# A change to a kernel

A Trainium2 kernel in raw Bass. Each change is traced through the code before it is run; then its result is given, and at the end why.

## The inputs

From the reference program:

~~~python
D_MODEL = 1024
BATCH = 1
SEQ = 256
DEPTH = 2
HEAD_DIM = 64
SB_HEADS = 8
DIFF_HEADS = 4
SB_WIDTH = SB_HEADS * HEAD_DIM
DIFF_QK_WIDTH = DIFF_HEADS * 2 * HEAD_DIM
DIFF_VDIM = 2 * HEAD_DIM
DIFF_WIDTH = DIFF_HEADS * DIFF_VDIM
MIX_WIDTH = SB_WIDTH + DIFF_WIDTH
QKV_WIDTH = 3 * SB_WIDTH + 2 * DIFF_QK_WIDTH + DIFF_WIDTH
SPLITS = [SB_WIDTH, 2 * SB_WIDTH, 3 * SB_WIDTH,
          3 * SB_WIDTH + DIFF_QK_WIDTH, 3 * SB_WIDTH + 2 * DIFF_QK_WIDTH]
Q_BLOCK = 128
N_BUCKETS = 32
MAX_DISTANCE = 128
D_FF_DENSE = 2816
N_EXPERTS = 8
TOP_K = 2
D_FF_EXPERT = 3584
MOE_BLOCK = 128
N_DENSE = (DEPTH + 1) // 2
N_MOE = DEPTH // 2
NORM_EPS = 1e-6
kernel_name = "hybrid_stickbreak_diffattn_moe"
_drawn_inputs = setup_inputs
def setup_inputs(seed: int = 0) -> dict:
    key = jax.random.key(seed)
    ks = jax.random.split(key, 24)
    f32 = jnp.float32
    nrm = lambda k, shape, s: jax.random.normal(k, shape, f32) * s
    gain = lambda k, shape: 1.0 + 0.02 * jax.random.normal(k, shape, f32)
    return {
        "x": jax.random.normal(ks[0], (BATCH, SEQ, D_MODEL), f32),
        "w_in": nrm(ks[1], (DEPTH, D_MODEL, QKV_WIDTH), D_MODEL ** -0.5),
        "w_out": nrm(ks[2], (DEPTH, MIX_WIDTH, D_MODEL), MIX_WIDTH ** -0.5),
        "attn_norm": gain(ks[3], (DEPTH, D_MODEL)),
        "ffn_norm": gain(ks[4], (DEPTH, D_MODEL)),
        "sb_out_norm": gain(ks[5], (DEPTH, HEAD_DIM)),
        "diff_subln": gain(ks[6], (DEPTH, DIFF_VDIM)),
        "lambda_q1": nrm(ks[7], (DEPTH, HEAD_DIM), 0.1),
        "lambda_k1": nrm(ks[8], (DEPTH, HEAD_DIM), 0.1),
        "lambda_q2": nrm(ks[9], (DEPTH, HEAD_DIM), 0.1),
        "lambda_k2": nrm(ks[10], (DEPTH, HEAD_DIM), 0.1),
        "rel_bias": nrm(ks[11], (N_BUCKETS, DIFF_HEADS), 0.5),
        "dense_w_gate": nrm(ks[12], (N_DENSE, D_MODEL, D_FF_DENSE), D_MODEL ** -0.5),
        "dense_w_up": nrm(ks[13], (N_DENSE, D_MODEL, D_FF_DENSE), D_MODEL ** -0.5),
        "dense_w_down": nrm(ks[14], (N_DENSE, D_FF_DENSE, D_MODEL), D_FF_DENSE ** -0.5),
        "router_w": nrm(ks[15], (N_MOE, D_MODEL, N_EXPERTS), D_MODEL ** -0.5),
        "expert_w_gate": nrm(ks[16], (N_MOE, N_EXPERTS, D_MODEL, D_FF_EXPERT), D_MODEL ** -0.5),
        "expert_w_up": nrm(ks[17], (N_MOE, N_EXPERTS, D_MODEL, D_FF_EXPERT), D_MODEL ** -0.5),
        "expert_w_down": nrm(ks[18], (N_MOE, N_EXPERTS, D_FF_EXPERT, D_MODEL), D_FF_EXPERT ** -0.5),
        "final_norm": gain(ks[19], (D_MODEL,)),
    }
def setup_inputs(seed=0):
    import zlib
    import numpy as np
    out = dict(_drawn_inputs(seed))
    spreads = {}
    factors = {'lambda_q2': 3.016, 'final_norm': 2.843}
    for name, (base, spread) in spreads.items():
        noise = np.random.default_rng([zlib.crc32(name.encode()), seed]).standard_normal(out[name].shape)
        drawn = base * np.exp(spread * noise) if base else spread * noise
        out[name] = __import__('jax').numpy.asarray(drawn.astype(out[name].dtype))
    for name, factor in factors.items():
        out[name] = (out[name] * factor).astype(out[name].dtype)
    return out
~~~

## The kernel

This version passes the check below. Parts that the changes do not touch are left out, as marked.

~~~python
from contextlib import ExitStack
import math
import numpy as np
import concourse.bass as bass
from concourse import mybir
F32 = mybir.dt.float32
F32R = mybir.dt.float32r
BF16 = mybir.dt.bfloat16
I32 = mybir.dt.int32
ALU = mybir.AluOpType
ACT = mybir.ActivationFunctionType
AX = mybir.AxisListType
P = 128
D = 1024
S = 256
TT = S // P
KT = D // P
# ... lines 18 to 21 left out
FD = 2816
# ... lines 23 to 25 left out
CH = 512
# ... lines 27 to 32 left out
D_FULL = FD // CH
D_REST = FD - D_FULL * CH
FT = FD // P
E_CH = FE // CH
PROJ = 12
QK_PIECES = 8
WOUT = 4
DENSE_GU = 4 * D_FULL + 2
# ... lines 41 to 54 left out
C_ID, C_NTRI, C_NONE, C_TRIS, C_ONE, C_IOTA = (P * i for i in range(6))
# ... lines 56 to 92 left out
def build(nc, x, w_in, w_out, attn_norm, ffn_norm, sb_out_norm, diff_subln, lambda_q1, lambda_k1,
          lambda_q2, lambda_k2, rel_bias, dense_w_gate, dense_w_up, dense_w_down, router_w,
          expert_w_gate, expert_w_up, expert_w_down, final_norm, consts, out):
    with ExitStack() as ctx:
        def sb(name, shape, dt=F32, stack=ctx):
            return stack.enter_context(nc.sbuf_tensor(name, shape, dt))
        def sem(name):
            return ctx.enter_context(nc.semaphore(name))
# ... lines 101 to 106 left out
        hn = sb("hn", [P, TT, D])
# ... lines 108 to 114 left out
        row_ss, row_ln, row_rstd, row_fine, row_var, row_tmp = (
            sb(n, [P, TT]) for n in ("row_ss", "row_ln", "row_rstd", "row_fine", "row_var", "row_tmp"))
        head_ss, head_ln, head_rstd, head_fine, head_var, head_tmp = (
            sb(n, [P, 16]) for n in ("head_ss", "head_ln", "head_rstd", "head_fine", "head_var", "head_tmp"))
        nlam = sb("nlam", [P, DEPTH])
        bias = sb("bias", [P, DF_HEADS, S])
        ps = ctx.enter_context(nc.psum_tensor("ps", [P, 8, 512], F32))
        until_experts = ExitStack()
        aT_hi = sb("aT_hi", [P, KT, S], F32R, until_experts)
        aT_lo = sb("aT_lo", [P, KT, S], F32R, until_experts)
        with ExitStack() as phase:
            def sp_(name, shape, dt=F32):
                return sb(name, shape, dt, phase)
            qk_sb = sp_("qk_sb", [P, 8, S])
            qk_df = sp_("qk_df", [P, 8, S])
# ... lines 130 to 133 left out
            sq_df = hn[:, :, 0:HALF]
            spl = sp_("spl", [P, 2, 2, ZW])
            zb = hn[:].rearrange("p t (i c k) -> p (t i) c k", i=2, c=2)
# ... lines 137 to 144 left out
            with ExitStack() as early:
                lam_in = sb("lam_in", [P, 4, DEPTH, HD], F32, early)
                lam_pr = sb("lam_pr", [P, 2, DEPTH, HD], F32, early)
                lam_s = sb("lam_s", [P, 2, DEPTH], F32, early)
                lam_e = sb("lam_e", [P, 2, DEPTH], F32, early)
                lam_d = sb("lam_d", [P, DEPTH], F32, early)
                bkt = sb("bkt", [N_BUCKETS + 1, 384 + DF_HEADS], F32, early)
                vrow = sb("vrow", [DF_HEADS, 384], F32, early)
                flip = sb("flip", [P, P], F32, early)
                norm_rows = sb("norm_rows", [2 * DEPTH * KT, P], F32, early)
                head_rows = sb("head_rows", [2 * DEPTH, P], F32, early)
                diag = sb("diag", [P, TT, P], F32, early)
                rB = sb("rB", [P, S], F32, early)
            att = sp_("att", [P, PAIRS, 2, ZW])
        with ExitStack() as phase:
# ... lines 160 to 165 stand in the diff
                return sb(name, shape, dt, phase)
            xe_hi = se("xe_hi", [P, KT, P], F32R)
            xe_lo = se("xe_lo", [P, KT, P], F32R)
            y_of = se("y_of", [P, 2, TT, D])
            ye_hi = se("ye_hi", [P, D], F32R)
            with ExitStack() as router:
                rT = sb("rT", [P, KT, S], F32, router)
# ... lines 173 to 179 left out
            sil = se("sil", [P, 2, CH])
            hid = se("hid", [P, 2, CH])
# ... lines 182 to 220 left out
        ident = cst[:, C_ID:C_ID + P]
        neg_tri = cst[:, C_NTRI:C_NTRI + P]
        neg_one = cst[:, C_NONE:C_NONE + P]
        ones = cst[:, C_ONE:C_ONE + P]
        iota = cst[:, C_IOTA:C_IOTA + P]
        raw_in = [sem(f"raw_in{i}") for i in range(RAW)]
        hi_ready, lo_ready, piece_used = sem("hi_ready"), sem("lo_ready"), sem("piece_used")
# ... lines 228 to 235 left out
        r_done, diag_done, rB_spread, rB_saved = (sem(n) for n in ("r_done", "diag_done", "rB_spread", "rB_saved"))
        xg_done, rows_scaled, rw_ready = sem("xg_done"), sem("rows_scaled"), sem("rw_ready")
        x_c0 = [sem("x_c0_0"), sem("x_c0_1")]
        x_done, tile0_done = [sem("x_done0"), sem("x_done1")], sem("tile0_done")
# ... lines 240 to 244 left out
        t_done, t_hi, t_lo = sem("t_done"), sem("t_hi"), sem("t_lo")
        q_df_saved, k_df_saved, q_sb_saved, k_sb_saved, v_sb_saved = (
            sem(n) for n in ("q_df_saved", "k_df_saved", "q_sb_saved", "k_sb_saved", "v_sb_saved"))
        z_done, absz_done, ln_done, sp_done, spm_done, tri_done, a_done, am_done, pv_done = (
            sem(n) for n in ("z_done", "absz_done", "ln_done", "sp_done", "spm_done", "tri_done", "a_done", "am_done", "pv_done"))
        z0_done, zd0_done, v_df_saved = sem("z0_done"), sem("zd0_done"), sem("v_df_saved")
        sbo_saved = sem("sbo_saved")
        zd_done, mx_done, e_done, w_done, wt_done, wt_saved, pvd_done = (
            sem(n) for n in ("zd_done", "mx_done", "e_done", "w_done", "wt_done", "wt_saved", "pvd_done"))
# ... lines 254 to 261 stand in the diff
        esilu_done, ehid_done, et_done, eh_hi, eh_lo = (
            sem(n) for n in ("esilu_done", "ehid_done", "et_done", "eh_hi", "eh_lo"))
        y_first, y_hi, y_lo = sem("y_first"), sem("y_hi"), sem("y_lo")
        v0_done, out0_done = sem("v0_done"), sem("out0_done")
        sc_done = [sem("sc_done0"), sem("sc_done1")]
        hot_t, hot_saved, hot_ready, last_hot = (sem(n) for n in ("hot_t", "hot_saved", "hot_ready", "last_hot"))
# ... lines 268 to 281 left out
        def halves(view, col):
            return [view[:, 4 * h:4 * h + 4, col:col + CH] for h in range(2)]
        sources = []
        for l in range(DEPTH):
            for u in UNITS:
                sources += halves(win_v[l], u * CH)
            per_unit = [halves(wout_v[l], u * CH) for u in range(WOUT // 2)]
            sources += [unit[h] for h in (1, 0) for unit in per_unit]
            if l == 0:
                for n in range(D_FULL):
                    sources += halves(gate_v, n * CH) + halves(up_v, n * CH)
                sources += [gate_v[:, :, D_FULL * CH:FD], up_v[:, :, D_FULL * CH:FD]]
# ... lines 294 to 306 left out
        ROUNDS = PER_BLOCK // RAW
        def landed(n, b=None):
            return 16 * (n // RAW + 1) if b is None else b * (16 * ROUNDS) + 16 * (n // RAW + 1)
        def nth(n, b=None):
            return n if b is None else b * PER_BLOCK + n
        def place(n):
# ... lines 313 to 321 stand in the diff
            act.wait_ge(raw_in[n % RAW], landed(n, b))
            if n >= SPL:
                act.wait_ge(piece_used, nth(n - SPL + 1, b))
            first = PIECE // 2 if b is None and n == 0 else 0
            nc.scalar.activation(half_of(w_hi, n, first), raw[:, n % RAW, first:PIECE], ACT.Copy).then_inc(hi_ready, 1)
        def split_lo(dve, n, b=None):
            dve.wait_ge(hi_ready, nth(n + 1, b))
            nc.vector.tensor_tensor(half_of(w_lo, n), raw[:, n % RAW, :],
                                    half_of(w_hi, n).bitcast(F32), ALU.subtract).then_inc(lo_ready, 1)
        def x_slot(m, k):
            return (k + KT // 2) % KT if m == 1 else k
        block = ctx.enter_context(nc.Block())
        @block.sync
        def _(sp):
# ... lines 336 to 392 left out
            sp.dma_start(out[0, 0:P, :], hn[:, 0, :]).then_inc(out_sent, 16)
            sp.wait_ge(out_sent, 16 * TT)
        @block.gpsimd
        def _(pool):
            pool.dma_start(norm_rows[DEPTH * KT:2 * DEPTH * KT, :], ffn_norm.rearrange("l (k p) -> (l k) p", p=P)).then_inc(ffn_rows_in, 16)
# ... lines 398 to 400 left out
            pool.dma_start(bias_up, bass.AP(scratch.tensor, 0, [[1, P], [384, DF_HEADS], [1, S]])).then_inc(bias_in, 16)
# ... lines 402 to 431 left out
            for i in range(2):
                for t in range(TT):
                    pool.indirect_dma_start(x_rows, bass.IndirectOffsetOnAxis(ap=dest_i[:, i, t:t + 1], axis=0),
                                            hn[:, t, :], None).then_inc(x_sent, 16)
# ... lines 436 to 448 left out
        def _(pe):
            def add(o, stationary, moving, start=False, stop=False):
                return pe.matmul(o, stationary, moving, start=start, stop=stop, skip_group_check=True)
            def keep_running(count, bank):
                for i in range(count):
                    pe.matmul(ps[:, bank, 0:P], ident, ident, start=True, stop=True, skip_group_check=True)
            def high(n, b=None):
                pe.wait_ge(hi_ready, nth(n + 1, b))
                return half_of(w_hi, n)
# ... lines 458 to 464 stand in the diff
                    return w[:, k * CH + ct * P:k * CH + ct * P + P]
                hi = half_of(w_hi, n)
                if n == 0:
                    pe.wait_ge(first_half, 1)
                for k in range(4):
                    if n > 0 and k == 0 or n == 0 and k == 2:
# ... lines 471 to 488 stand in the diff
                for t in tiles:
                    o, at = ps[:, bank + t, :], slice(t * P, t * P + P)
                    for k in range(4):
                        add(o, aT_hi[:, 4 * half + k, at], hi[:, k * CH:k * CH + CH], start=(half == opens and k == 0))
                    for k in range(4):
                        add(o, aT_lo[:, 4 * half + k, at], hi[:, k * CH:k * CH + CH])
                    lo = low(n)
                    for k in range(4):
                        last = add(o, aT_hi[:, 4 * half + k, at], lo[:, k * CH:k * CH + CH], stop=(half != opens and k == 3))
                    if ends and t == 0:
                        last.then_inc(tile0_done, 1)
                if t == TT - 1:
                    last.then_inc(piece_used, 1)
            def turn_rows(pairs):
                for t in range(TT):
                    for i, j in enumerate(pairs):
                        for q in range(2):
                            last = pe.transpose(ps[:, 6 + i, (2 * q + t) * P:(2 * q + t) * P + P],
                                                hn[:, t, (2 * j + q) * P:(2 * j + q) * P + P], ident)
                        if t == TT - 1:
                            last.then_inc(t_done, 1)
            def turn_x(m, pairs, bank=6, tiles=range(TT)):
                for t in tiles:
                    if m == 0:
                        pe.wait_ge(x_in[t], 16)
                    elif pairs == (0, 1):
                        pe.wait_ge(x_c0[t], m)
                    else:
                        pe.wait_ge(x_done[t], m)
                    for i, j in enumerate(pairs):
                        for q in range(2):
                            last = pe.transpose(ps[:, bank + i, (2 * q + t) * P:(2 * q + t) * P + P],
                                                xs[:, t, (2 * j + q) * P:(2 * j + q) * P + P], ident)
                        if t == TT - 1:
                            last.then_inc(t_done, 1)
            pe.wait_ge(ident_in, 16)
            turn_x(0, (0, 1, 2, 3), 4)
            pe.wait_ge(norms_in, 16)
            pe.wait_ge(ffn_rows_in, 16)
            pe.transpose(ps[:, 3, 0:2 * DEPTH * KT], norm_rows[:], ident[0:2 * DEPTH * KT, 0:2 * DEPTH * KT]).then_inc(gT_turned, 1)
            keep_running(5, 0)
            for l in range(DEPTH):
                n0 = LAYER1 * l
                def turn_second():
                    turn_x(2 * l, (2, 3))
# ... lines 534 to 549 left out
                def add_stays(g):
                    pe.wait_ge(spm_done, PAIRS * l + g + 1)
                    for m in range(2):
                        bank = ps[:, (2, 4)[g % 2] + m, :]
                        pe.matmul(bank[:, 0:ZW], neg_tri, spl[:, g % 2, m, :], start=False, stop=False, skip_group_check=True)
                        last = pe.matmul(bank[:, P:S], neg_one, spl[:, g % 2, m, S:ZW], start=False, stop=True,
                                         skip_group_check=True)
# ... lines 557 to 571 left out
                def scores(h):
                    if h >= 1:
                        pe.wait_ge(mx_done, STEPS * l + 2 * h)
                    for t in range(TT):
                        for c in range(2):
                            q = qk_df[HD * c:HD * c + HD, h, t * P:t * P + P]
                            k = qk_df[HD * c:HD * c + HD, 4 + h, 0:P * (t + 1)]
                            last = pe.matmul(ps[:, 4 + c, S * t:S * t + P * (t + 1)], q, k, start=True, stop=True,
                                             skip_group_check=True)
# ... lines 581 to 590 left out
                def df_values():
                    pe.wait_ge(wt_saved, STEPS * (l + 1))
                    for j in range(STEPS):
                        h, t = j // 2, j % 2
                        c = slice(2 * HD * h, 2 * HD * h + 2 * HD)
                        for kb in range(t + 1):
                            at = P * (t + kb)
# ... lines 598 to 600 left out
                for half in range(2):
                    if l == 0 and half == 0:
                        pe.wait_ge(t_hi, 2)
                    else:
                        pe.wait_ge(t_lo, 12 * l + 2 + 2 * half)
# ... lines 606 to 614 left out
                pe.matmul(ps[:, 6, 0:S], ones, diag[:].rearrange("p t k -> p (t k)"), start=True, stop=True,
                          skip_group_check=True).then_inc(rB_spread, 1)
# ... lines 617 to 619 left out
                if l == 0:
                    pe.wait_ge(small_in, 16 * 3)
                    pe.transpose(ps[:, 5, 0:2 * DEPTH], head_rows[:], ident[0:2 * DEPTH, 0:2 * DEPTH]).then_inc(gC_turned, 1)
# ... lines 623 to 649 left out
                rows_of(8, 0, tiles=(1,))
                for j in range(4, 6):
                    turn_weights(j)
                rows_of(9, 0, tiles=(0,))
                add_stays(0)
                rows_of(9, 0, tiles=(1,))
# ... lines 656 to 660 left out
                rows_of(10, 0, tiles=(0,))
                z_pair(2)
                pe.wait_ge(v_df_saved, TT * l + 2)
                rows_of(10, 0, tiles=(1,))
                df_values()
                add_stays(1)
                rows_of(11, 0, tiles=(0,))
                add_stays(2)
                z_pair(3)
                rows_of(11, 0, tiles=(1,))
# ... lines 671 to 678 left out
                def w_out(i, tiles=range(TT), ends=False):
                    rows_out(n0 + PROJ + i, 2 + 2 * (i % 2), 1 - i // 2, ends, 1, tiles)
                pe.wait_ge(t_lo, 12 * l + 6)
# ... lines 682 to 686 left out
                pe.wait_ge(sb_rows, TT * (l + 1))
                turn_rows((0, 1))
                w_out(1, (1,))
                pe.wait_ge(t_lo, 12 * l + 8)
                w_out(2, ends=True)
                w_out(3, (0,), ends=True)
# ... lines 693 to 740 stand in the diff
                            for f in range(2):
                                add(ps[:, 2 * c + t, :], rows[:, 2 * i + f, at], hi[:, f * D + c * CH:f * D + c * CH + CH],
                                    start=(first and f == 0))
                    def down_lo(i, c, t):
                        lo, at = low(PROJ + WOUT + DENSE_GU + i), slice(t * P, t * P + P)
                        for f in range(2):
                            last = add(ps[:, 2 * c + t, :], hT_hi[:, 2 * i + f, at], lo[:, f * D + c * CH:f * D + c * CH + CH],
                                       stop=(i == DENSE_DN - 1 and f == 1))
# ... lines 749 to 756 stand in the diff
                        for c in range(2):
                            for t in range(TT):
                                last = down_lo(i, c, t)
                        last.then_inc(piece_used, 1)
                    pe.wait_ge(hT_lo_done, D_FULL + 1)
                    for c in range(2):
                        for t in range(TT):
                            if (c, t) == (1, 1):
                                turn_x(2, (0, 1))
                            down_hi(DENSE_DN - 2, c, t)
                            last = down_lo(DENSE_DN - 2, c, t)
                            if (c, t) == (1, 1):
                                last.then_inc(piece_used, 1)
# ... lines 770 to 773 left out
                            elif c == 0:
                                last.then_inc(c0_done, 1)
                            else:
                                last.then_inc(piece_used, 1)
            def logits(k):
                for t in range(TT):
                    last = pe.matmul(ps[:, 0, t * NE:t * NE + NE], rT[:, k, t * P:t * P + P], rw[:, k, :],
                                     start=(t == 0 and k == 0), stop=(k == KT - 1), skip_group_check=True)
                return last
            pe.wait_ge(rT_done, 2)
            turn_x(2 * DEPTH - 1, (2, 3), tiles=(0,))
# ... lines 785 to 787 left out
            turn_x(2 * DEPTH - 1, (2, 3), tiles=(1,))
# ... lines 789 to 798 left out
            pe.matmul(ps[:, 6, 0:NE], counts[:, 0, :], chosen[:, 0, :], start=True, stop=True, skip_group_check=True)
            pe.matmul(ps[:, 6, NE:2 * NE], counts[:, 0, :], chosen[:, 1, :], start=True, stop=False, skip_group_check=True)
            pe.matmul(ps[:, 6, NE:2 * NE], counts[:, 1, :], chosen[:, 0, :], start=False, stop=True, skip_group_check=True)
            pe.matmul(ps[:, 6, 2 * NE:3 * NE], counts[:, 1, :], chosen[:, 0, :], start=True, stop=False, skip_group_check=True)
            pe.matmul(ps[:, 6, 2 * NE:3 * NE], counts[:, 1, :], chosen[:, 1, :], start=False, stop=True,
                      skip_group_check=True).then_inc(pos_done, 1)
# ... lines 805 to 826 left out
            def expert_block(b, first, last_block=False):
                def expert_in(kind, c, half):
                    n = MOE0 + AT[(kind, c, half)]
                    hi = high(n, b)
# ... lines 831 to 837 left out
                    lo = low(n, b)
                    for k in range(4):
                        last = add(o, xe_hi[:, 4 * half + k, :], lo[:, k * CH:k * CH + CH], stop=(half == 1 and k == 3))
                    last.then_inc(piece_used, 1)
# ... lines 842 to 846 left out
                def expert_down(c, half):
                    n = MOE0 + AT[("down", c, half)]
                    hi = high(n, b)
# ... lines 850 to 858 left out
                    lo = low(n, b)
# ... lines 860 to 863 left out
                    last.then_inc(piece_used, 1)
                def down_by_columns(c):
                    pe.wait_ge(eh_lo, b * E_CH + c + 1)
                    for o in range(2):
                        for half in range(2):
                            n = MOE0 + AT[("down", c, half)]
                            hi = high(n, b)
# ... lines 871 to 873 left out
                            lo = low(n, b)
# ... lines 875 to 877 left out
                            if o == 1:
                                last.then_inc(piece_used, 1)
# ... lines 880 to 919 left out
        def _(act):
            act.dma_start(cst[:, C_ID:C_ID + P], consts[:, C_ID:C_ID + P]).then_inc(ident_in, 16)
            act.dma_start(norm_rows[0:DEPTH * KT, :], attn_norm.rearrange("l (k p) -> (l k) p", p=P)).then_inc(norms_in, 16)
            steps = [0]
            def link(ins):
                steps[0] += 1
                ins.then_inc(act_chain, 1)
                act.wait_ge(act_chain, steps[0])
            def copy(dst, src, scale=1.0):
                return nc.scalar.activation(dst, src, ACT.Copy, scale=scale)
            def both(banks):
                return banks.rearrange("p a s -> p (a s)")
# ... lines 932 to 947 left out
            def turned(r, pairs, scale, bank=6, place=0):
                for i, j in enumerate(pairs):
                    act.wait_ge(t_done, 4 * r + place + i + 1)
                    copy(both(aT_hi[:, 2 * j:2 * j + 2, :]), ps[:, bank + i, :], scale).then_inc(t_hi, 1)
            def turned_x(r, pairs, bank=6):
                m, l = 2 * (r // 3) + r % 3 // 2, r // 3
                for i, j in enumerate(pairs):
# ... lines 955 to 958 left out
                    last.then_inc(t_hi, 1)
            def router_rows(pairs):
                for i, j in enumerate(pairs):
                    act.wait_ge(t_done, 4 * 5 + j + 1)
                    copy(both(rT[:, 2 * j:2 * j + 2, :]), ps[:, 6 + i, :]).then_inc(rT_done, 1)
            nc.scalar.preload_act_table_set("natural_log_exp_and_others")
            for l in range(DEPTH):
# ... lines 966 to 996 left out
                def keep_turned(j):
                    act.wait_ge(wt_done, STEPS * l + j + 1)
                    h, t = j // 2, j % 2
                    copy(wT[:, h, P * t:P * t + P * (t + 1)], ps[:, 6 + t, 0:P * (t + 1)]).then_inc(wt_saved, 1)
                split_hi(act, n0 + 3)
                act.wait_ge(piece_used, n0 + 2)
                copy(both(qk_df[:, 0:4, :]), both(ps[:, 0:2, :]), HD ** -0.5).then_inc(q_df_saved, 1)
# ... lines 1004 to 1020 left out
                split_hi(act, n0 + 10)
# ... lines 1022 to 1026 left out
                split_hi(act, n0 + 11)
# ... lines 1028 to 1030 left out
                split_hi(act, n0 + 12)
# ... lines 1032 to 1035 left out
                split_hi(act, n0 + 13)
# ... lines 1037 to 1043 left out
                act.wait_ge(piece_used, n0 + 12)
                act.wait_ge(r_done, 2 * l + 1)
                for t in range(TT):
                    copy(v_sb[:, t, :], ps[:, t, :], row_fine[:, t:t + 1]).then_inc(v_sb_saved, 1)
                act.wait_ge(gC_saved, 1)
                turned(3 * l + 1, (2, 3), gC[:, 1, l:l + 1])
                split_hi(act, n0 + 14)
                weights(3)
                act.wait_ge(pv_done, PAIRS * (l + 1))
                nc.scalar.activation(sq_sb, both(ps[:, 0:2, :]), ACT.Square).then_inc(ss_done, 1)
                act.wait_ge(head_sums, 2 * l + 2)
                inverse_root(head_rstd[:], head_ln[:], head_ss[:], HD).then_inc(head_rstd_done, 1)
                split_hi(act, n0 + 15)
                turned(3 * l + 1, (0, 1), gC[:, 0, l:l + 1], place=2)
                split_hi(act, n0 + 16)
                split_hi(act, n0 + 17)
                if l == 0:
                    turned_x(2, (0, 1))
                    row_norms(1)
                    turned_x(2, (2, 3))
                    split_hi(act, n0 + 18)
# ... lines 1065 to 1095 stand in the diff
                        split_hi(act, i)
                    nc.scalar.preload_act_table_set("natural_log_exp_and_others")
            junk = [tile[:].rearrange("p a n -> p (a n)") for tile in (sil, hid)]
            router_rows((0, 1))
            square_rows(3, 0, junk[0])
            router_rows((2,))
            square_rows(3, 1, junk[1])
            row_root(3)
            split_hi(act, MOE0 + 2)
            act.wait_ge(gap_done, 1)
            nc.scalar.activation(ed[:], dm[:], ACT.Exp).then_inc(ge_done, 1)
            nc.scalar.preload_act_table(ACT.Silu)
            def scale_rows():
                act.wait_ge(ga_done, 2)
                act.wait_ge(r_done, 4)
                for t in range(TT):
                    copy(hn[:, t, :], hn[:, t, :], row_fine[:, t:t + 1]).then_inc(rows_scaled, 1)
            def gathered(count):
                for j in range(2):
                    act.wait_ge(ga_done, (count - 1) * 2 + j + 1)
                    copy(both(xe_hi[:, 4 * j:4 * j + 4, :]), ps[:, 1 + 2 * j, :]).then_inc(ga_hi, 1)
            def output_hi(o):
                copy(ye_hi[:, o * CH:o * CH + CH], ps[:, 4 + o, :]).then_inc(y_hi, 1)
            def output_rows(b):
                act.wait_ge(piece_used, nth(MOE0, b))
                copy(yrow[:], both(ps[:, 4:6, :])).then_inc(y_saved, 1)
            def expert_block(b, first, last_block=False):
                def hi_of(kind, c, half):
                    if not (first and AT[(kind, c, half)] < SPL):
                        split_hi(act, MOE0 + AT[(kind, c, half)], b)
                def silu(c):
                    act.wait_ge(piece_used, nth(MOE0 + AT[("up", c, 1)] + 1, b))
                    nc.scalar.activation(sil[:, c % 2, :], ps[:, c % 2, :], ACT.Silu).then_inc(esilu_done, 1)
                for c in range(E_CH + 1):
# ... lines 1130 to 1133 left out
                    if c > 0:
                        silu(c - 1)
                    elif not first:
# ... lines 1137 to 1144 left out
                    if c > 0:
                        act.wait_ge(et_done, b * E_CH + c)
                        copy(both(he_hi[:, (c - 1) % 2]), ps[:, 7, :]).then_inc(eh_hi, 1)
# ... lines 1148 to 1165 left out
            act.wait_ge(piece_used, nth(MOE0, blocks))
# ... lines 1167 to 1182 left out
            nc.scalar.activation(row_rstd[:], row_ln[:], ACT.Exp, scale=-0.5).then_inc(row_rstd_done, 1)
            act.wait_ge(r_done, 5)
            act.wait_ge(xg_done, 2)
            copy(hn[:, 0, :], hn[:, 0, :], row_fine[:, 0:1]).then_inc(out0_done, 1)
            act.wait_ge(out_rows, 1)
            act.dma_start(out[0, P:2 * P, :], hn[:, 1, :]).then_inc(out_sent, 16)
        @block.vector
        def _(dve):
            steps = [0]
            def link(ins):
                steps[0] += 1
                ins.then_inc(dve_chain, 1)
                dve.wait_ge(dve_chain, steps[0])
            V = nc.vector
            def both(banks):
                return banks.rearrange("p a s -> p (a s)")
# ... lines 1199 to 1204 left out
            def root(m):
# ... lines 1206 to 1208 left out
                refine(row_fine[:], row_rstd[:], row_var[:], row_tmp[:]).then_inc(r_done, 1)
                dve.wait_ge(r_done, m + 1)
# ... lines 1211 to 1213 left out
            def turned(r, pairs, gain_column, place=0):
                for i, j in enumerate(pairs):
                    dve.wait_ge(t_hi, 4 * r + place + i + 1)
                    low_part(both(aT_lo[:, 2 * j:2 * j + 2, :]), ps[:, 6 + i, :], gain_column,
                             both(aT_hi[:, 2 * j:2 * j + 2, :])).then_inc(t_lo, 1)
            def turned_x(r, pairs, bank=6):
                m, l = 2 * (r // 3) + r % 3 // 2, r // 3
                for i, j in enumerate(pairs):
                    dve.wait_ge(t_hi, 4 * r + j + 1)
# ... lines 1223 to 1226 left out
                    last.then_inc(t_lo, 1)
            def add_half(m, c, t):
# ... lines 1229 to 1231 left out
                elif c == 1:
                    dve.wait_ge(piece_used, end)
                elif m == 2:
                    dve.wait_ge(c0_done, 1)
                else:
                    dve.wait_ge(piece_used, end - 1)
# ... lines 1238 to 1241 left out
            V.tensor_copy(gT[:].rearrange("p m k -> p (m k)"), ps[:, 3, 0:2 * DEPTH * KT]).then_inc(gT_saved, 1)
            dve.wait_ge(gT_saved, 1)
            for l in range(DEPTH):
# ... lines 1245 to 1276 left out
                def scores(s):
# ... lines 1278 to 1283 left out
                    at = S * (s % 2)
# ... lines 1285 to 1296 left out
                def rows(c0, t, n_heads):
# ... lines 1298 to 1302 left out
                V.tensor_copy(rB[:], ps[:, 6, 0:S]).then_inc(rB_saved, 1)
# ... lines 1304 to 1317 left out
                dve.wait_ge(piece_used, n0 + 4)
                V.tensor_tensor(qk_df[:, 4:8, :], four(ps[:, 2:4, :]), r_columns, ALU.mult).then_inc(k_df_saved, 1)
                split_lo(dve, n0 + 6)
                if l == 0:
                    dve.wait_ge(bias_mm, 1)
                    V.tensor_copy(bias[:].rearrange("p h k -> p (h k)"), both(ps[:, 6:8, :])).then_inc(bias_done, 1)
# ... lines 1324 to 1337 left out
                dve.wait_ge(piece_used, n0 + 6)
# ... lines 1339 to 1348 left out
                dve.wait_ge(piece_used, n0 + 8)
# ... lines 1350 to 1358 left out
                dve.wait_ge(piece_used, n0 + 10)
                for t in range(TT):
                    V.tensor_scalar(v_df[:, t, :], ps[:, t, :], row_fine[:, t:t + 1], None, ALU.mult).then_inc(v_df_saved, 1)
                minus_abs(1)
                split_lo(dve, n0 + 12)
# ... lines 1364 to 1366 left out
                split_lo(dve, n0 + 13)
# ... lines 1368 to 1377 left out
                for t in range(TT):
                    V.tensor_tensor(rows(HALF, t, DF_HEADS), ps[:, 6 + t, :].rearrange("p (h d) -> p h d", h=DF_HEADS),
# ... lines 1380 to 1383 left out
                split_lo(dve, n0 + 14)
# ... lines 1385 to 1390 left out
                for t in range(TT):
                    V.tensor_tensor(rows(0, t, SB_HEADS), ps[:, t, :].rearrange("p (h d) -> p h d", d=HD),
                                    over_d(head_fine[:, 8 * t:8 * t + 8], SB_HEADS), ALU.mult).then_inc(sb_rows, 1)
                split_lo(dve, n0 + 15)
                turned(3 * l + 1, (0, 1), gC[:, 0, l:l + 1], place=2)
                split_lo(dve, n0 + 16)
# ... lines 1397 to 1399 left out
                if l == 0:
                    add_half(m, 1, 0)
                    turned_x(2, (0, 1))
                    add_half(m, 1, 1)
                    split_lo(dve, 17)
                    turned_x(2, (2, 3))
                    root(1)
# ... lines 1407 to 1439 stand in the diff
                        split_lo(dve, i)
                    for t in range(TT):
                        add_half(2, 0, t)
                    add_half(2, 1, 0)
                    turned_x(3, (0, 1))
                    add_half(2, 1, 1)
                    split_lo(dve, LAYER1 + 1)
                    turned_x(3, (2, 3))
                    split_lo(dve, LAYER1 + 2)
            def with_gain(t):
                return V.tensor_tensor(hn[:, t, :], xs[:, t, :], gain[:], ALU.mult)
            V.tensor_copy(counts[:].rearrange("p a k -> p (a k)"), cst[:, C_TRIS:C_TRIS + 2 * P])
            split_lo(dve, MOE0 + 1)
# ... lines 1453 to 1459 left out
            V.tensor_copy(both(rT[:, 6:8, :]), ps[:, 7, :]).then_inc(rT_last, 1)
            with_gain(1).then_inc(xg_done, 1)
            def row(a, width=NE):
                return cst[:, a:a + width]
            def over_e(a):
                return a.unsqueeze(2).to_broadcast([P, TT, NE])
            dve.wait_ge(lg_done, 1)
            link(V.tensor_copy(lg[:].rearrange("p t e -> p (t e)"), ps[:, 0, 0:TT * NE]))
            others = lg[:].unsqueeze(2).to_broadcast([P, TT, NE, NE])
            own = lg[:].unsqueeze(3).to_broadcast([P, TT, NE, NE])
# ... lines 1470 to 1472 left out
            link(V.tensor_tensor(ahead[:, :, :, 1, :], ahead[:, :, :, 1, :],
                                 upto.unsqueeze(1).to_broadcast([P, TT, NE, NE]), ALU.mult))
# ... lines 1475 to 1477 left out
            V.scalar_tensor_tensor(out=taken[:], in0=rank[:, :, 0], scalar=2.0, in1=row_fine[:], op0=ALU.is_le, op1=ALU.mult)
# ... lines 1479 to 1489 left out
            V.tensor_tensor(dm[:], dm[:], row_fine[:], ALU.mult).then_inc(gap_done, 1)
# ... lines 1491 to 1544 left out
            def gathered(halves_before):
                for j in range(2):
                    dve.wait_ge(ga_hi, halves_before + j + 1)
                    V.tensor_tensor(both(xe_lo[:, 4 * j:4 * j + 4, :]), ps[:, 1 + 2 * j, :],
                                    both(xe_hi[:, 4 * j:4 * j + 4, :]).bitcast(F32), ALU.subtract).then_inc(ga_lo, 1)
            def output_lo(o):
                dve.wait_ge(y_hi, o + 1)
                half = slice(o * CH, o * CH + CH)
                V.tensor_tensor(ye_lo[:, half], ps[:, 4 + o, :], ye_hi[:, half].bitcast(F32), ALU.subtract).then_inc(y_lo, 1)
# ... lines 1554 to 1558 left out
            def expert_block(b, first, last_block=False):
# ... lines 1560 to 1562 left out
                for c in range(E_CH + 1):
# ... lines 1564 to 1578 left out
                    if c > 0:
                        dve.wait_ge(eh_hi, b * E_CH + c)
                        V.tensor_tensor(both(he_lo[:, (c - 1) % 2]), ps[:, 7, :], both(he_hi[:, (c - 1) % 2]).bitcast(F32),
                                        ALU.subtract).then_inc(eh_lo, 1)
# ... lines 1583 to 1628 left out
            V.tensor_tensor(hn[:, 0, :], xs[:, 0, :], gain[:], ALU.mult).then_inc(xg_done, 1)
# ... lines 1630 to 1633 left out
            refine(row_fine[:], row_rstd[:], row_var[:], row_tmp[:]).then_inc(r_done, 1)
            dve.wait_ge(r_done, 5)
# ... lines 1636 to 1653 left out
~~~

## The check

Each version is built for the chip and then run in the instruction-level simulator with its race detector on. The run must end, and the outputs must be finite and agree with the reference within bounds. A version can fail by a data race, a semaphore race, a deadlock, NaN or inf, wrong values, a read of memory that it has not written, or a refusal by the build. The simulator fills memory that was never written with NaN and refuses most reads of bytes that still belong to an earlier tile. The race detector takes semaphore waits and drains, with what follows from them, as order. Queue order serves between TensorE's matmuls and transposes, except in the row-tile case below; on another engine it does not order a compute instruction's write after an earlier compute instruction's read, whatever the distance. It also counts as data races, when nothing orders them, two engines on one PSUM bank and 32-partition quadrant, reads included; two matmuls from different row tiles of one tiling mode into one bank and quadrant; and two Pool instructions in which different Q7 cores both read or both write the same 16 partitions, the cores being counted from each operand's start partition. A wait on an engine's compute instruction covers its earlier compute instructions. Most reads of SBUF or PSUM bytes last written under another tensor's name are refused, padding included.

## Change 1, to the kernel above

~~~diff
--- before.py
+++ after.py
@@ -160,6 +160,8 @@
             hT_hi = sb("hT_hi", [P, FT, S], F32R, phase)
             hT_lo = sb("hT_lo", [P, FT, S], F32R, phase)
             zero = sb("zero", [P, D], F32, phase)
+            diag_dense = sb("diag_dense", [P, TT, P], F32, phase)
+            rB_dense = sb("rB_dense", [P, S], F32, phase)
         until_experts.close()
         with ExitStack() as phase:
             def se(name, shape, dt=F32):
@@ -254,8 +256,10 @@
         lam_sum, lam_exp = sem("lam_sum"), sem("lam_exp")
         vrow_mm, vrow_done, scratch_done, bias_in = sem("vrow_mm"), sem("vrow_done"), sem("scratch_done"), sem("bias_in")
         bias_mm, bias_done = sem("bias_mm"), sem("bias_done")
-        silu_done, hid_done, hT_turned, hT_hi_done, hT_lo_done = (
-            sem(n) for n in ("silu_done", "hid_done", "hT_turned", "hT_hi_done", "hT_lo_done"))
+        gate_scaled, silu_done, hid_done, hT_hi_done, hT_lo_done = (
+            sem(n) for n in ("gate_scaled", "silu_done", "hid_done", "hT_hi_done", "hT_lo_done"))
+        dense_diag_done, dense_r_spread, dense_r_saved = (
+            sem(n) for n in ("dense_diag_done", "dense_r_spread", "dense_r_saved"))
         rT_done, rT_last, lg_done, gap_done, ge_done, chosen_done, pos_done, tab_done = (
             sem(n) for n in ("rT_done", "rT_last", "lg_done", "gap_done", "ge_done", "chosen_done", "pos_done", "tab_done"))
         ga_done, ga_hi, ga_lo = sem("ga_done"), sem("ga_hi"), sem("ga_lo")
@@ -313,9 +317,8 @@
             at = n % LAYER1
             if n >= MOE0:
                 return 16
-            if at < QK_PIECES:
-                return 32
-            return 0 if PROJ + WOUT + 4 * D_FULL <= n < PROJ + WOUT + DENSE_GU else 16
+            by_columns = at < QK_PIECES or PROJ + WOUT <= n < PROJ + WOUT + DENSE_GU
+            return 32 if by_columns else 16
         def half_of(w, n, begin=0, end=PIECE):
             return w[:, n % SPL, place(n) + begin:place(n) + end]
         def split_hi(act, n, b=None):
@@ -458,7 +461,7 @@
             def low(n, b=None):
                 pe.wait_ge(lo_ready, nth(n + 1, b))
                 return half_of(w_lo, n)
-            def columns_out(n, bank, half, turn_others=None):
+            def columns_out(n, bank, half, turn_others=None, opens=0, lo_rows=0):
                 def out_tile(ct):
                     return ps[:, bank + ct // 2, (ct % 2) * S:(ct % 2) * S + S]
                 def part(w, k, ct):
@@ -471,18 +474,20 @@
                         pe.wait_ge(hi_ready, n + 1)
                     for ct in range(4):
                         add(out_tile(ct), part(hi, k, ct), aT_hi[:, 4 * half + k, :],
-                            start=(half == 0 and k == 0 and ct % 2 == 0))
+                            start=(half == opens and k == 0 and ct % 2 == 0))
                 if n == 0:
                     pe.wait_ge(t_lo, 2)
                 if turn_others:
                     turn_others()
+                if lo_rows:
+                    pe.wait_ge(t_lo, lo_rows)
                 for k in range(4):
                     for ct in range(4):
                         add(out_tile(ct), part(hi, k, ct), aT_lo[:, 4 * half + k, :])
                 lo = low(n)
                 for k in range(4):
                     for ct in range(4):
-                        last = add(out_tile(ct), part(lo, k, ct), aT_hi[:, 4 * half + k, :], stop=(half == 1 and k == 3))
+                        last = add(out_tile(ct), part(lo, k, ct), aT_hi[:, 4 * half + k, :], stop=(half != opens and k == 3))
                 last.then_inc(piece_used, 1)
             def rows_out(n, bank, half, ends=False, opens=0, tiles=range(TT)):
                 hi = high(n)
@@ -693,48 +698,48 @@
                 turn_x(2 * l + 1, (0, 1))
                 w_out(3, (1,))
                 if l == 0:
-                    def turn_dense(n):
-                        pe.wait_ge(hid_done, n + 1)
-                        width = CH if n < D_FULL else D_REST
-                        for f in range(width // P):
-                            for t in range(TT):
-                                last = pe.transpose(ps[:, 4 * (n % 2) + f // 2, (f % 2) * S + t * P:(f % 2) * S + t * P + P],
-                                                    hn[:, n % 2, t * width + f * P:t * width + f * P + P], ident)
-                        last.then_inc(hT_turned, 1)
                     def rest_out(n, bank):
-                        hi, lo = high(n), low(n)
-                        for t in range(TT):
-                            o, at = ps[:, bank, t * D_REST:t * D_REST + D_REST], slice(t * P, t * P + P)
+                        def part(w, k, ct):
+                            return w[:, k * D_REST + ct * P:k * D_REST + ct * P + P]
+                        def out_tile(ct):
+                            return ps[:, bank, ct * S:ct * S + S]
+                        hi = high(n)
+                        for rows in (aT_hi, aT_lo):
                             for k in range(KT):
-                                w = slice(k * D_REST, k * D_REST + D_REST)
-                                add(o, aT_hi[:, x_slot(1, k), at], hi[:, w], start=(t == 0 and k == 0))
-                                add(o, aT_lo[:, x_slot(1, k), at], hi[:, w])
-                                last = add(o, aT_hi[:, x_slot(1, k), at], lo[:, w], stop=(k == KT - 1))
+                                for ct in range(D_REST // P):
+                                    add(out_tile(ct), part(hi, k, ct), rows[:, x_slot(1, k), :],
+                                        start=(rows is aT_hi and k == 0 and ct == 0))
+                        lo = low(n)
+                        for k in range(KT):
+                            for ct in range(D_REST // P):
+                                last = add(out_tile(ct), part(lo, k, ct), aT_hi[:, x_slot(1, k), :], stop=(k == KT - 1))
                         last.then_inc(piece_used, 1)
-                    for n in range(D_FULL + 1):
+                    def turn_dense_rows():
+                        pe.wait_ge(t_lo, 10)
+                        turn_x(1, (2, 3))
+                    for n in range(D_FULL):
                         if n >= 2:
                             pe.wait_ge(hT_lo_done, n - 1)
                         g = PROJ + WOUT + 4 * n
                         bank = 4 * (n % 2)
                         if n == 0:
-                            pe.wait_ge(t_lo, 10)
-                            rows_out(g, bank, 1, opens=1, tiles=(0,))
-                            turn_x(1, (2, 3))
-                            rows_out(g, bank, 1, opens=1, tiles=(1,))
-                            pe.wait_ge(t_lo, 12)
-                            rows_out(g + 1, bank, 0, opens=1)
-                        elif n < D_FULL:
-                            rows_out(g, bank, 1, opens=1)
-                            rows_out(g + 1, bank, 0, opens=1)
+                            pe.wait_ge(t_hi, 10)
+                            columns_out(g, bank, 1, turn_dense_rows, opens=1, lo_rows=10)
+                            pe.wait_ge(t_hi, 12)
+                            columns_out(g + 1, bank, 0, opens=1, lo_rows=12)
+                            pe.wait_ge(dense_diag_done, 1)
+                            pe.matmul(ps[:, 6, 0:S], ones, diag_dense[:].rearrange("p t k -> p (t k)"), start=True, stop=True,
+                                      skip_group_check=True).then_inc(dense_r_spread, 1)
                         else:
-                            rest_out(g, bank)
-                        if n > 0:
-                            turn_dense(n - 1)
-                        if n < D_FULL:
-                            rows_out(g + 2, bank + 2, 1, opens=1)
-                            rows_out(g + 3, bank + 2, 0, opens=1)
-                        else:
-                            rest_out(g + 1, bank + 2)
+                            if n == 1:
+                                pe.wait_ge(dense_r_saved, 1)
+                            columns_out(g, bank, 1, opens=1)
+                            columns_out(g + 1, bank, 0, opens=1)
+                        columns_out(g + 2, bank + 2, 1, opens=1)
+                        columns_out(g + 3, bank + 2, 0, opens=1)
+                    pe.wait_ge(hT_lo_done, D_FULL - 1)
+                    rest_out(PROJ + WOUT + 4 * D_FULL, 4 * (D_FULL % 2))
+                    rest_out(PROJ + WOUT + 4 * D_FULL + 1, 4 * (D_FULL % 2) + 2)
                     def down_hi(i, c, t):
                         hi, at = high(PROJ + WOUT + DENSE_GU + i), slice(t * P, t * P + P)
                         for rows, first in ((hT_hi, i == 0), (hT_lo, False)):
@@ -749,8 +754,6 @@
                         return last
                     pe.wait_ge(hT_lo_done, D_FULL)
                     for i in range(DENSE_DN - 2):
-                        if i == 1:
-                            turn_dense(D_FULL)
                         for c in range(2):
                             for t in range(TT):
                                 down_hi(i, c, t)
@@ -1065,31 +1068,26 @@
                     def chunk(n):
                         return D_REST * TT if n == D_FULL else 2 * CH
                     def silu(n):
-                        act.wait_ge(piece_used, min(PROJ + WOUT + 4 * n + 4, PROJ + WOUT + DENSE_GU))
-                        act.wait_ge(r_done, 2)
-                        for t in range(TT):
-                            at = slice(t * chunk(n) // TT, (t + 1) * chunk(n) // TT)
-                            last = nc.scalar.activation(hn[:, n % 2, at], both(ps[:, 4 * (n % 2):4 * (n % 2) + 2, :])[:, at],
-                                                        ACT.Silu, scale=row_fine[:, t:t + 1])
-                        last.then_inc(silu_done, 1)
+                        act.wait_ge(gate_scaled, n + 1)
+                        h = hn[:, n % 2, 0:chunk(n)]
+                        nc.scalar.activation(h, h, ACT.Silu).then_inc(silu_done, 1)
                     def keep_hidden(n):
-                        act.wait_ge(hT_turned, n + 1)
-                        copy(both(hT_hi[:, 4 * n:4 * n + chunk(n) // S, :]),
-                             both(ps[:, 4 * (n % 2):4 * (n % 2) + 2, :])[:, 0:chunk(n)]).then_inc(hT_hi_done, 1)
+                        act.wait_ge(hid_done, n + 1)
+                        copy(both(hT_hi[:, 4 * n:4 * n + chunk(n) // S, :]), hn[:, n % 2, 0:chunk(n)]).then_inc(hT_hi_done, 1)
                     for n in range(D_FULL):
                         g = PROJ + WOUT + 4 * n
                         split_hi(act, g + 3)
-                        split_hi(act, g + 4)
                         if n > 0:
                             keep_hidden(n - 1)
+                        split_hi(act, g + 4)
+                        silu(n)
                         split_hi(act, g + 5)
                         split_hi(act, g + 6)
-                        silu(n)
                     g = PROJ + WOUT + 4 * D_FULL
+                    split_hi(act, g + 3)
                     keep_hidden(D_FULL - 1)
-                    split_hi(act, g + 3)
+                    silu(D_FULL)
                     split_hi(act, g + 4)
-                    silu(D_FULL)
                     split_hi(act, g + 5)
                     keep_hidden(D_FULL)
                     for i in range(g + 6, LAYER1 + 1):
@@ -1407,33 +1405,49 @@
                     split_lo(dve, 18)
                     def chunk(n):
                         return D_REST * TT if n == D_FULL else 2 * CH
+                    def columns_of(first_bank, n):
+                        return both(ps[:, first_bank:first_bank + 2, :])[:, 0:chunk(n)].rearrange("p (f s) -> p f s", s=S)
+                    def hidden(n):
+                        return hn[:, n % 2, 0:chunk(n)].rearrange("p (f s) -> p f s", s=S)
+                    def roots(n):
+                        return rB_dense[:].unsqueeze(1).to_broadcast([P, chunk(n) // S, S])
+                    def scale_gate(n):
+                        dve.wait_ge(piece_used, PROJ + WOUT + 4 * n + (2 if n < D_FULL else 1))
+                        V.tensor_tensor(hidden(n), columns_of(4 * (n % 2), n), roots(n), ALU.mult).then_inc(gate_scaled, 1)
                     def times_up(n):
+                        dve.wait_ge(piece_used, PROJ + WOUT + 4 * n + (4 if n < D_FULL else 2))
                         dve.wait_ge(silu_done, n + 1)
-                        for t in range(TT):
-                            at = slice(t * chunk(n) // TT, (t + 1) * chunk(n) // TT)
-                            h = hn[:, n % 2, at]
-                            last = V.scalar_tensor_tensor(out=h, in0=both(ps[:, 4 * (n % 2) + 2:4 * (n % 2) + 4, :])[:, at],
-                                                          scalar=row_fine[:, t:t + 1], in1=h, op0=ALU.mult, op1=ALU.mult)
-                        last.then_inc(hid_done, 1)
+                        link(V.tensor_tensor(hidden(n), hidden(n), columns_of(4 * (n % 2) + 2, n), ALU.mult))
+                        V.tensor_tensor(hidden(n), hidden(n), roots(n), ALU.mult).then_inc(hid_done, 1)
                     def keep_hidden(n):
                         dve.wait_ge(hT_hi_done, n + 1)
-                        kept = slice(4 * n, 4 * n + chunk(n) // S)
-                        V.tensor_tensor(both(hT_lo[:, kept, :]), both(ps[:, 4 * (n % 2):4 * (n % 2) + 2, :])[:, 0:chunk(n)],
-                                        both(hT_hi[:, kept, :]).bitcast(F32), ALU.subtract).then_inc(hT_lo_done, 1)
+                        kept = both(hT_hi[:, 4 * n:4 * n + chunk(n) // S, :])
+                        V.tensor_tensor(both(hT_lo[:, 4 * n:4 * n + chunk(n) // S, :]), hn[:, n % 2, 0:chunk(n)],
+                                        kept.bitcast(F32), ALU.subtract).then_inc(hT_lo_done, 1)
                     for n in range(D_FULL):
                         g = PROJ + WOUT + 4 * n
+                        if n == 0:
+                            for t in range(TT):
+                                last = V.tensor_scalar(diag_dense[:, t, :], ident, row_fine[:, t:t + 1], None, ALU.mult)
+                            last.then_inc(dense_diag_done, 1)
                         split_lo(dve, g + 3)
-                        split_lo(dve, g + 4)
                         if n > 0:
                             keep_hidden(n - 1)
+                        else:
+                            dve.wait_ge(dense_r_spread, 1)
+                            V.tensor_copy(rB_dense[:], ps[:, 6, 0:S]).then_inc(dense_r_saved, 1)
+                            dve.wait_ge(dense_r_saved, 1)
+                        scale_gate(n)
+                        split_lo(dve, g + 4)
                         split_lo(dve, g + 5)
                         split_lo(dve, g + 6)
                         times_up(n)
                     g = PROJ + WOUT + 4 * D_FULL
+                    split_lo(dve, g + 3)
                     keep_hidden(D_FULL - 1)
-                    split_lo(dve, g + 3)
+                    scale_gate(D_FULL)
+                    times_up(D_FULL)
                     split_lo(dve, g + 4)
-                    times_up(D_FULL)
                     split_lo(dve, g + 5)
                     keep_hidden(D_FULL)
                     for i in range(g + 6, LAYER1 + 1):
~~~

### Trace

1. Hunks in order.
- Tensors `diag_dense` [P,2,128] and `rB_dense` [P,256] join the dense phase, 1 KiB each per partition.
- Semaphores: `hT_turned` goes; `gate_scaled`, `dense_diag_done`, `dense_r_spread`, `dense_r_saved` come.
- `place` gives 32 to pieces 16..37; they had 16, or 0 for the rest pieces.
- `columns_out` gains `opens` and `lo_rows`.
- PE dense loop: gate and up are computed feature-major, the transposes go, and a spread matmul into bank 6 is added. `turn_dense(D_FULL)` leaves the down loop.
- ACT: `silu` works in place on hn, and `keep_hidden` copies from hn.
- DVE: diag, the rB copy, `scale_gate`, a two-step `times_up`, and `keep_hidden` reading hn.

2. Constants. D_FULL=5, D_REST=256, FT=22, DENSE_GU=22. Gate/up pieces are 16..37. Down pieces start at 38; two feature tiles each gives 11, so LAYER1 is 49. SPL is left out; 3 fits the pre-split up to `MOE0 + 2`.

3. Does offset 32 fit a slot? Pieces 0..7 already use 32 with a full PIECE, and a rest piece is 8*256=2048, as large as 4*512. `split_hi`, `split_lo`, `high` and `low` all go through `place(n)`, so reader and writer agree.

4. Arithmetic of `columns_out(g, 0, 1, ..., opens=1)`. Piece 16 holds x rows k=0..3. `x_slot(1, k)` puts these in slots 4..7, and half=1 reads slots 4..7. Piece 17 holds k=4..7 and reads slots 0..3. The start flag falls on k=0 with ct 0 and 2, once per bank. Per the Trainium skill's PSUM page that clears the whole bank's bits, so ct 1 and 3 overwrite at k=0 and accumulate afterwards. Piece 17 has half != opens and never starts. Sound.

5. `rest_out`: one bank, ct*256, start only at aT_hi, k=0, ct=0. At k=0 ct=1 finds clear bits and overwrites. The terms are hi*hi, hi*lo and lo*hi over all eight k, with `x_slot`. The output is 512 columns, which `columns_of` reads as chunk(5)=512.

6. Are the aT rows present? `pe.wait_ge(t_hi, 10)` covers r=2 pairs 0 and 1 (9, 10), which are slots 4..7. The lo pass comes after `t_lo` 10 in `turn_dense_rows`. That wait also closes the ACT and DVE reads of banks 6,7 before `turn_x(1, (2, 3))` rewrites them. Piece 17 waits t_hi 12, then t_lo 12.

7. Bank 6 for the spread: `lo_rows=12` in piece 17 means DVE has finished reading banks 6,7. DVE copies after `dense_r_spread`. PE enters banks 4..7 only after `dense_r_saved`. Banks 2,3 for the n=0 up pieces are free because `turn_x(1, (2, 3))` waited x_done for both t. Banks 0,1 are covered by `sb_rows`.

8. Values of rB: ones.T @ diag gives row_fine[s] on each partition at column t*128+s. `root(1)` ends in `dve.wait_ge(r_done, m + 1)` before the diag reads row_fine. DVE waits on its own `dense_r_saved` before using rB_dense. The product is silu(gate*r)*up*r, as before.

9. Layout: partition = feature within tile ct, column = token. hn flat is f*256+s, which is exactly hT_hi[:, 4n+f, s]. Down reads `rows[:, 2 * i + f, at]` with features on partitions. For n=5 tiles 20,21 are filled and piece i=10 uses them.

10. Operand rules: `scale_gate` has one PSUM input and one SBUF broadcast; the first multiply in `times_up` has one PSUM input; the second has SBUF inputs both starting at partition 0. All legal. The DVE read-after-write between the two multiplies has `link`, which waits dve_chain.

11. hn hazards. Can `scale_gate(2)` overwrite hn[:,0] while DVE `keep_hidden(0)` still reads it? DVE queue order alone would not serve. `scale_gate(2)` waits piece_used 26. PE did piece 24 only after `pe.wait_ge(hT_lo_done, 1)`, so the read is finished. The ACT copy is covered by hT_hi_done 1. For n=3 the same chain has hT_lo_done 2. For n=4, 3; for n=5, 4.

12. First trip: `scale_gate(0)` overwrites hn, which held the attention rows and then ACT's row squares. PE's `turn_rows` reads precede piece 17 on its queue, and piece_used 18 is waited. Earlier DVE writes were seen by PE through `sb_rows`. ACT's row squares precede the row root that `root(1)` consumed.

13. After the block: the last hn reads are DVE `keep_hidden(5)` and ACT's copy. PE waits hT_lo_done 6 before pieces 47 and 48, and the layer-1 writes follow c0_done or piece_used from these. row_fine's reader, the diag, is covered through dense_diag_done, PE and piece_used.

14. Deadlock, n=0, with SPL 3. ACT split 19 needs piece_used 17. PE piece 16 needs lo 17, t_lo 10 and x_done, all before the DVE loop. PE then needs lo 18 and the diag, which DVE issues before `split_lo(19)`. DVE waits spread, then piece_used 18, and gives gate_scaled 1. ACT split 20 needs 18, then silu(0), then split 21 (19) and 22 (20). Piece 18 has lo 19 and piece 19 has lo 20. DVE `split_lo` 20 is fed before silu; 21 and 22 after it. `times_up(0)` gets piece_used 20.

15. Middle trip n=2, g=24: PE needs hT_lo_done 1, given in DVE trip 1 after hT_hi_done 1, which ACT gives after split 23 (piece_used 21). Piece 24's lo came at the same trip. ACT split 27 needs 25, split 28 needs 26, and `scale_gate(2)` needs 26. No cycle.

16. Tail, g=36: PE waits hT_lo_done 4 (DVE trip 4), and rest pieces 36, 37 have lo 37, 38 from that trip. ACT split 39 needs 37; keep(4) needs hid_done 5, whose `times_up(4)` needs 36; silu(5) needs gate_scaled 6, which needs 37. `times_up(5)` needs 38. ACT split 41 needs 39, piece 38, which needs hT_lo_done 5 and lo 39, both given earlier. Then keep(5) and hT_lo_done 6 follow.

17. Banks in the tail: down uses 0..3 while DVE still reads 4 and 6. Banks 0..3 were last read by `scale_gate(4)` and `times_up(4)`, before hT_lo_done 5. `turn_x(2, (0, 1))` into 6,7 waits x_c0, which DVE gives after `times_up(5)`.

18. New tensors' bytes: they start 22528+22528+4096=49152 B into the phase and share space with attention tensors partly left out. The earlier PE reads there precede w_out, whose results DVE awaited in `add_half`. In layer 1, writers come after the piece_used chain. Whether a set-once tensor or early expert DMA lies at those 2 KiB is not printed. The total space cannot be formed, and growth is 2 KiB in a phase unlikely to be the peak.

19. Weighing: no fault was found. The riskiest access is DVE's rewrite of hn[:, n % 2] after its own read in `keep_hidden(n-2)`, closed by `pe.wait_ge(hT_lo_done, n - 1)` followed by the piece_used wait in `scale_gate`. The remaining doubt is the unseen layout. The forecast is a pass.

Verdict before the run: it passes the check (chance of passing: 85 in 100).

### Result

The version passed the check. It also gave the right result on a Trainium2 chip.

## Why change 1 passed

A near version failed with a data race:

~~~text
PsumBankConflict: PSUM bank conflict (core 0): PE WRITE(ps) and the earlier DVE READ(ps) both use PSUM bank 6, partitions 0-31, and nothing orders them: the earlier instruction is DVE instruction #125 and engine PE is only synchronized with DVE instructions through #123.
[cut]
~~~

From that version to this one:

~~~diff
--- before.py
+++ after.py
@@ -716,4 +716,5 @@
                         last.then_inc(piece_used, 1)
                     def turn_dense_rows():
+                        pe.wait_ge(t_lo, 10)
                         turn_x(1, (2, 3))
                     for n in range(D_FULL):
~~~

The easiest place to break was PSUM bank 6 at the first gate piece. `columns_out(g, bank, 1, turn_dense_rows, opens=1, lo_rows=10)` runs its callback before its own `pe.wait_ge(t_lo, lo_rows)`, and the callback's `turn_x(1, (2, 3))` transposes into banks 6 and 7. DVE reads those banks in `turned_x(2, (0, 1))` to form the low parts. The earlier `pe.wait_ge(t_hi, 10)` covers only ACT's reads. `pe.wait_ge(t_lo, 10)` inside `turn_dense_rows` holds PE until both DVE reads are done.

The near version lacks just that line, and its message reports a PE write against a DVE read of bank 6. `x_done` does not replace it: DVE issues `add_half(m, 1, 0)`, then `turned_x(2, (0, 1))`, then `add_half(m, 1, 1)`. The wait for t=0 therefore ends before the reads. This fits PE knowing DVE only through #123 while the read is #125; the ids' exact lines are likely, since both helpers are partly left out.

The PSUM page and the check both state the rule: two engines on one bank and quadrant need order, reads included. Before the change `pe.wait_ge(t_lo, 10)` stood ahead of the first `rows_out`.

The trace in hindsight. The forecast was right. Step 6 decided it: it found that `t_lo` 10 inside `turn_dense_rows` closes the DVE reads of banks 6 and 7 before the transposes. 

Step 19 called a different access the riskiest, the reuse of `hn`. Its wait counts recount correctly, but the near version shows the bank 6 order to be just as exposed.

Step 2 inferred SPL = 3. Steps 7 and 12 rested partly on left-out lines of `add_half` and the row squares, and step 18 left the layout under the new tensors open. The simulator pass settles those doubts for the checker, and the separate chip result was right.

To carry over. When a transpose into a shared PSUM bank moves into a callback that runs ahead of a helper's own wait, check that PE has waited, in the callback or before it, for every engine still reading that bank. A wait on the high-part copies does not cover the low-part reads.
